# A change to a kernel

A Trainium2 kernel in Tile for eight cores. Each change is traced through the code before it is run; then its result is given, and at the end why.

## The inputs

From the reference program:

~~~python
D_MODEL = 1024
BATCH = 1
SEQ = 1024
DEPTH = 2
CTX_LEN = 256
GRID_W = 64
EPS = 1e-6
SSD_HEADS = 16
SSD_HEAD_DIM = 64
SSD_WIDTH = SSD_HEADS * SSD_HEAD_DIM
SSD_GROUPS = 2
SSD_STATE = 128
SSD_CONV = 5
SSD_CHUNK = 128
SSD_XBC = SSD_WIDTH + 2 * SSD_GROUPS * SSD_STATE
DT_MIN = 0.001
DT_MAX = 0.1
ATT_HEADS = 8
ATT_KV_HEADS = 2
ATT_HEAD_DIM = 64
ATT_WIDTH = ATT_HEADS * ATT_HEAD_DIM
ATT_KV_WIDTH = ATT_KV_HEADS * ATT_HEAD_DIM
WINDOW = 128
ATT_BLOCK = 128
ROPE_BASE = 10000.0
CONV_WIDTH = 512
CONV_KERNEL = 31
MIX_WIDTH = SSD_WIDTH + ATT_WIDTH + CONV_WIDTH
IN_SIZES = (SSD_XBC, SSD_WIDTH, 2 * SSD_HEADS, ATT_WIDTH, ATT_KV_WIDTH, ATT_KV_WIDTH, ATT_WIDTH, 2 * CONV_WIDTH, CONV_WIDTH)
IN_WIDTH = sum(IN_SIZES)
kernel_name = 'hybrid_ssd_swa_conformer_prefix_block'
_drawn_inputs = setup_float32
def setup_float32(seed: int = 0) -> dict:
    key = jax.random.key(0)
    ks = jax.random.split(key, 24)
    f32 = jnp.float32
    def nrm(k, shape, s):
        return jax.random.normal(k, shape, f32) * s
    u = jax.random.uniform(ks[10], (DEPTH, 2, SSD_HEADS), f32)
    dt0 = jnp.exp(u * (math.log(DT_MAX) - math.log(DT_MIN)) + math.log(DT_MIN))
    return {
        'x': nrm(ks[0], (BATCH, SEQ, D_MODEL), 1.0),
        'c': nrm(ks[1], (BATCH, D_MODEL), 1.0),
        'ctx': nrm(ks[2], (BATCH, CTX_LEN, D_MODEL), 1.0),
        'c_ctx': nrm(ks[3], (D_MODEL,), 1.0),
        'w_mod': nrm(ks[4], (DEPTH, D_MODEL, 3 * D_MODEL), 0.5 * D_MODEL ** -0.5),
        'b_mod': nrm(ks[5], (DEPTH, 3 * D_MODEL), 0.02),
        'norm_w': 1.0 + nrm(ks[6], (DEPTH, D_MODEL), 0.02),
        'w_in': nrm(ks[7], (DEPTH, D_MODEL, IN_WIDTH), D_MODEL ** -0.5),
        'ssd_conv_w': nrm(ks[8], (DEPTH, SSD_CONV, SSD_XBC), SSD_CONV ** -0.5),
        'ssd_conv_b': nrm(ks[9], (DEPTH, SSD_XBC), 0.02),
        'ssd_dt_bias': dt0 + jnp.log(-jnp.expm1(-dt0)),
        'ssd_a_log': jnp.log(jax.random.uniform(ks[11], (DEPTH, 2, SSD_HEADS), f32, 1.0, 16.0)),
        'ssd_d': 1.0 + nrm(ks[12], (DEPTH, SSD_HEADS), 0.1),
        'ssd_norm_w': 1.0 + nrm(ks[13], (DEPTH, SSD_WIDTH), 0.02),
        'attn_sink': nrm(ks[14], (DEPTH, ATT_HEADS), 0.5),
        'conv_dw_w': nrm(ks[15], (DEPTH, CONV_KERNEL, CONV_WIDTH), CONV_KERNEL ** -0.5),
        'conv_dw_b': nrm(ks[16], (DEPTH, CONV_WIDTH), 0.02),
        'conv_ln_w': 1.0 + nrm(ks[17], (DEPTH, CONV_WIDTH), 0.02),
        'conv_ln_b': nrm(ks[18], (DEPTH, CONV_WIDTH), 0.02),
        'conv_pw_w': nrm(ks[19], (DEPTH, CONV_WIDTH, CONV_WIDTH), CONV_WIDTH ** -0.5),
        'conv_pw_b': nrm(ks[20], (DEPTH, CONV_WIDTH), 0.02),
        'w_out': nrm(ks[21], (DEPTH, MIX_WIDTH, D_MODEL), MIX_WIDTH ** -0.5),
        'final_norm_w': 1.0 + nrm(ks[22], (D_MODEL,), 0.02),
    }
def setup_float32(seed=0):
    import zlib
    import numpy as np
    out = dict(_drawn_inputs(seed))
    spreads = {}
    factors = {'ctx': 4.62,
     'norm_w': 6.397,
     'ssd_conv_b': 6.573,
     'ssd_d': 5.122,
     'ssd_norm_w': 8.0,
     'attn_sink': 8.0,
     'conv_dw_b': 8.0,
     'conv_ln_w': 8.0,
     'conv_ln_b': 8.0,
     'conv_pw_b': 8.0,
     'final_norm_w': 2.815}
    for name, (base, spread) in spreads.items():
        noise = np.random.default_rng([zlib.crc32(name.encode()), seed]).standard_normal(out[name].shape)
        drawn = base * np.exp(spread * noise) if base else spread * noise
        out[name] = jnp.asarray(drawn.astype(out[name].dtype))
    for name, factor in factors.items():
        out[name] = (out[name] * factor).astype(out[name].dtype)
    return out
def setup_inputs():
    return {k: jnp.asarray(v).astype(jnp.bfloat16) for k, v in setup_float32(0).items()}
~~~

## The kernel

This version passes the check below. Parts that the changes do not touch are left out, as marked.

~~~python
import numpy as np
import ml_dtypes
import concourse.bass as bass
from concourse import mybir
F32 = mybir.dt.float32
BF = mybir.dt.bfloat16
HF = mybir.dt.float16
AF = mybir.ActivationFunctionType
OP = mybir.AluOpType
AX = mybir.AxisListType
GROUPS = [list(range(8))]
EPS = 1e-6
BIG = -1e30
W8 = ("core_a", "core_b", "hbm")
O_X, O_B, O_C, O_Z, O_DT, O_Q, O_K, O_V, O_AG, O_VAL, O_GT, O_CG = (
    0, 1024, 1280, 1536, 2560, 2592, 3104, 3232, 3360, 3872, 4384, 4896)
def input_shard_spec():
    return {
        "x": (None, W8, None),
        "ctx": (None, W8, None),
        "w_mod": (None, None, W8),
        "b_mod": (None, W8),
# ... lines 23 to 54 left out
def kernel(tc, ins, outs):
    nc = tc.nc
    V, A, G, PE = nc.vector, nc.scalar, nc.gpsimd, nc.tensor
# ... lines 58 to 65 left out
    with st:
        P = st.enter_context(tc.tile_pool(name="persist", bufs=1))
        W = st.enter_context(tc.tile_pool(name="weights", bufs=1))
        WK = st.enter_context(tc.tile_pool(name="work", bufs=2))
        PS = st.enter_context(tc.tile_pool(name="psum", bufs=2, space=bass.MemoryType.PSUM))
        def mm():
            return PS.tile([128, 512], F32, name="mm", tag="mm", bufs=2)
        def bigp():
            return PS.tile([128, 1024], F32, name="bigp", tag="big", bufs=2)
        def smp(dt=F32, n=512):
            return PS.tile([128, n], dt, name="smp", tag="sm", bufs=2)
        flip = [0]
        def evac(out_, in_):
            flip[0] ^= 1
            if flip[0]:
                V.tensor_copy(out_, in_)
            else:
                A.copy(out_, in_)
        cst = P.tile([128, 11 * 128 + 64], BF, name="cst")
        rope = P.tile([128, 2048], HF, name="rope")
        idf = P.tile([128, 128], F32, name="idf")
        x_tok = WK.tile([128, 1024], BF, name="x_tok", tag="pre_x", bufs=1)
        c_tok = WK.tile([32, 1024], BF, name="c_tok", tag="bsend", bufs=1)
        crow = P.tile([38, 128], BF, name="crow")
        prow = P.tile([128, 2, 128], BF, name="prow")
        prowa = P.tile([16, 2, 128], BF, name="prowa")
        NSM = 16
        SM = 2 * 256
        rowt = WK.tile([1, SM + 2 * NSM], BF, name="rowt", tag="cv_b", bufs=1)
        wmod = [WK.tile([128, 8, 384], BF, name="wmod0", tag="sts", bufs=1), W.tile([128, 8, 384], BF, name="wmod1", tag="wo")]
# ... lines 96 to 99 left out
        def load_mod(l):
            for h in range(2):
                nc.sync.dma_start(out=wmod[l][:, 4 * h:4 * h + 4, :],
                                  in_=ins["w_mod"][l].rearrange("(k p) c -> p k c", p=128)[:, 4 * h:4 * h + 4, :])
# ... lines 104 to 146 left out
        def load_win_a(l):
            w = W.tile([128, 8, 516], BF, name="win", tag="win")
            src = ins["w_in"][l].rearrange("(k p) c -> p k c", p=128)
            off = 0
            for start, n in [(pid * 16 + O_B + 128 * i, 16) for i in range(4)] + [
                    (grp * 64 + O_V, 64), (pid * 2 + O_DT, 2), (pid * 2 + O_DT + 16, 2)]:
                nc.sync.dma_start(out=w[:, :, off:off + n], in_=src[:, :, bass.ds(start, n)])
                off += n
            return w
        wd = {"dt0": 128, "q": 132, "k": 196, "x": 260, "val": 388, "gt": 452}
        def load_win_b(l, w, hall):
            src = ins["w_in"][l].rearrange("(k p) c -> p k c", p=128)
            for nm, start, n in (
                ("q", pid * 64 + O_Q, 64), ("k", grp * 64 + O_K, 64), ("x", pid * 128 + O_X, 128),
                ("val", pid * 64 + O_VAL, 64), ("gt", pid * 64 + O_GT, 64),
            ):
                if hall is not None:
                    after(w[0:1, 0, wd[nm]:wd[nm] + 2].bitcast(F32), hall[0:1, 0, 0, 0:2].bitcast(F32))
                nc.sync.dma_start(out=w[:, :, wd[nm]:wd[nm] + n], in_=src[:, :, bass.ds(start, n)])
        def after(dst, src):
            V.tensor_copy(dst, src)
        def load_gates(l, gate_):
            src = ins["w_in"][l].rearrange("(k p) c -> p k c", p=128)
            wz = W.tile([128, 8, 1024], BF, name="wz", tag="wz")
            wag = W.tile([128, 8, 512], BF, name="wag", tag="wag")
            wcg = W.tile([128, 8, 512], BF, name="wcg", tag="wcg")
            for w, o, n in ((wcg, O_CG, 512), (wag, O_AG, 512), (wz, O_Z, 1024)):
                if gate_ is not None:
                    after(w[0:1, 0, 0:2].bitcast(F32), gate_[0:1, 0, 0:2].bitcast(F32))
                nc.sync.dma_start(out=w[:], in_=src[:, :, o:o + n])
            return wz, wag, wcg
        def load_out(l, gate_):
            wpw = W.tile([128, 4, 512], BF, name="wpw", tag="wpw")
            wo = W.tile([128, 16, 1024], BF, name="wo", tag="wo")
            if gate_ is not None:
                after(wo[0:1, 0, 0:2].bitcast(F32), gate_[0:1, 0, 0:2].bitcast(F32))
                after(wpw[0:1, 0, 0:2].bitcast(F32), gate_[0:1, 0, 0:2].bitcast(F32))
            nc.sync.dma_start(out=wpw[:], in_=ins["conv_pw_w"][l].rearrange("(s p) c -> p s c", p=128))
            nc.sync.dma_start(out=wo[:], in_=ins["w_out"][l].rearrange("(k p) c -> p k c", p=128))
            return wpw, wo
        load_params()
        wins = [load_win_a(0)]
        IDN = cst[:, 0:128]
        idh = P.tile([128, 128], HF, name="idh")
        V.tensor_copy(idh[:], IDN)
        V.tensor_copy(idf[:], IDN)
        onesf = P.tile([128, 128], F32, name="onesf")
        V.memset(onesf[:], 1.0)
        ONES = cst[:, 128:256]
        UF = cst[:, 256:384]
        UB = cst[:, 384:512]
        MF = cst[:, 512:640]
        M4 = cst[:, 512:1024]
        MB = cst[:, 768:896]
        PERM = cst[:, 1024:1152]
        O512 = cst[:, 1152:1280]
        O1024 = cst[:, 1280:1408]
        STK = cst[:, 1408:1472]
        p = smp(BF, 128)
        PE.transpose(p[:, 0:38], crow[:], IDN[0:38, 0:38])
        ccol = P.tile([128, 38], F32, name="ccol")
        V.tensor_copy(ccol[:], p[:, 0:38])
        cth = P.tile([128, 16], F32, name="cth")
        cs2 = P.tile([128, 16], HF, name="cs2")
# ... lines 211 to 215 left out
        def bcast(out_ap, in_ap, **kw):
            with tc.collective(replica_groups=GROUPS, shared_outs=[out_ap], sems=1) as cc:
                (recv,) = cc.sems
                inc = cc.remote_dma_broadcast_einops(out_ap, in_ap, remote_sem=recv, **kw)
                cc.wait_inc(recv, inc, acquire=[out_ap])
                return cc.last_trigger.ins
        def modulation(l, pool, tag):
            modc = WK.tile([128, 6], F32, name="modc", tag="modc", bufs=1)
            modsb = WK.tile([6, 128], F32, name="modsb", tag="modsb", bufs=1)
            modall = pool.tile([6, 8, 128], F32, name="modall", tag=tag, bufs=1)
# ... lines 226 to 237 left out
        def modulation_rows(l):
            modall = modalls[l]
            p = smp(F32, 48)
            for t in range(8):
                PE.transpose(p[:, 6 * t:6 * t + 6], modall[:, t, :], idf[0:6, 0:6])
            m = P.tile([128, 24, 2], F32, name=f"mod{l}")
            V.tensor_copy(m[:].rearrange("p t c -> p (t c)"), p[:, 0:48])
            mods[l] = m
            a = P.tile([128, 8, 2], F32, name=f"asc{l}")
            V.tensor_scalar(a[:], m[:, 8:16, :], 1.0, None, OP.add)
            V.tensor_tensor(a[:], a[:], ccol[:, 16 + 8 * l:24 + 8 * l].unsqueeze(2).broadcast_to([128, 8, 2]), OP.mult)
            Asc[l] = a
        xT = P.tile([128, 8, 160], F32, name="xT")
# ... lines 251 to 265 left out
        def rstd_dve(out_, in_, n):
            xx = WK.tile([128, 160], F32, name="nx", tag="nx", bufs=2)
            tt = WK.tile([128, 160], F32, name="nt", tag="nt", bufs=2)
            xx, tt = xx[:, 0:n], tt[:, 0:n]
            V.tensor_scalar(xx, in_, EPS, None, OP.add)
            V.tensor_scalar(tt.bitcast(I32), xx.bitcast(I32), 1, None, OP.logical_shift_right)
            V.tensor_scalar(out_.bitcast(I32), tt.bitcast(I32), -1.0, 1597463007.0, OP.mult, OP.add)
            for _ in range(2):
                V.tensor_tensor(tt, out_, out_, OP.mult)
                V.scalar_tensor_tensor(tt, tt, -0.5, xx, OP.mult, OP.mult)
                V.scalar_tensor_tensor(out_, tt, 1.5, out_, OP.add, OP.mult)
        def tok_stat(ps, col, sqk, w, n, first, lasts):
            PE.matmul(ps[:, col:col + 1], lhsT=sqk[:, 0:128], rhs=w, start=first, stop=lasts, skip_group_check=True)
            if n == 160:
                PE.matmul(ps[:, col + 1:col + 2], lhsT=sqk[:, 32:160], rhs=w, start=False, stop=lasts,
                          skip_group_check=True)
        def tok_bcast(r, col, n, psum=None):
            dgr = WK.tile([128, 160], F32, name="dgr", tag="dgr", bufs=2)
            V.tensor_scalar(dgr[:, 0:128], idf[:], r[:, col:col + 1], None, OP.mult)
            if n == 160:
                V.tensor_scalar(dgr[:, 128:160], idf[:, 96:128], r[:, col + 1:col + 2], None, OP.mult)
            ps = (psum or smp)()
            PE.matmul(ps[:, 0:n], lhsT=onesf[:], rhs=dgr[:, 0:n], start=True, stop=True)
            return ps[:, 0:n]
        def rms_sq(k, n, sq, ps):
            A.activation(sq[:, k, 0:n], xT[:, k, 0:n], AF.Square)
            tok_stat(ps, 0, sq[:, k, :], O1024[:, 0:1], n, k == 0, k == 7)
        def rms_fin(n, ps):
            r = WK.tile([128, 4], F32, name="rtok", tag="rtok")
            rstd_dve(r[:, 0:2], ps[:, 0:2], 2)
            rb = tok_bcast(r, 0, n)
            xn = WK.tile([128, 8, 160], F32, name="xn", tag="ent", bufs=1)
            for h in range(4):
                V.tensor_tensor(xn[:, 2 * h:2 * h + 2, 0:n], xT[:, 2 * h:2 * h + 2, 0:n],
                                rb.unsqueeze(1).broadcast_to([128, 2, n]), OP.mult)
            return xn
        sq = WK.tile([128, 8, 160], BF, name="sq", tag="py", bufs=1)
# ... lines 303 to 307 left out
        sml = P.tile([128, 32], F32, name="sml")
        rowh = P.tile([128, 512], BF, name="rowh")
        G.memset(rowh[:], 0.0)
        def params_a():
            for l in range(2):
                p = smp(BF, 128)
                PE.transpose(p[:, 0:16], prowa[:, l, :], IDN[0:16, 0:16])
                t = P.tile([128, 16], F32, name=f"prma{l}")
# ... lines 316 to 321 left out
            for l in range(2):
                o = 16 * l
                t = P.tile([128, 4], F32, name=f"aneg{l}")
# ... lines 325 to 327 left out
                s8 = P.tile([128, 1], F32, name=f"sink8{l}")
# ... lines 329 to 332 left out
        def params_b():
            for l in range(2):
                p = smp(BF, 128)
                PE.transpose(p[:], prow[:, l, :], IDN)
                t = P.tile([128, 128], F32, name=f"prm{l}")
                V.tensor_copy(t[:], p[:])
                prm[l] = t
        def make_diags_a(l):
            dg = W.tile([128, 5, 128], BF, name="dg", tag="dg")
            db = W.tile([128, 3, 2, 64], BF, name="db", tag="db")
# ... lines 343 to 353 left out
        def make_diags_b(l):
            dw = W.tile([128, 17, 2, 64], BF, name="dw", tag="dw")
            G.memset(dw[:, 16, 0, :], 0.0)
            G.memset(dw[:, 0, 1, :], 0.0)
            for j in range(16):
                G.tensor_scalar(dw[:, j, 0, :], STK, prm[l][:, 92 + j:93 + j], 0.5, OP.mult, OP.mult)
                G.tensor_scalar(dw[:, j + 1, 1, :], STK, prm[l][:, 31 + j:32 + j], 0.5, OP.mult, OP.mult)
            return (dw,)
        def silu_gate(ps, out_, n, factor=0.5):
            th = WK.tile([128, 512], HF, name="th", tag="th", bufs=3)
            t = th[:, 0:n]
            A.activation(t, ps, AF.Tanh, scale=0.5)
            V.tensor_scalar(t, t, 1.0, factor, OP.add, OP.mult)
            V.tensor_tensor(out_, t, ps, OP.mult)
        qT = P.tile([128, 1280], HF, name="qT")
        kT = P.tile([128, 1280], HF, name="kT")
# ... lines 370 to 373 left out
        for l in range(2):
            last = l == 1
            NT = 128 if last else 160
            win = wins[l]
            hs = WK.tile([128, 8, 160], HF, name="hs", tag="hs", bufs=1)
# ... lines 379 to 385 left out
                        (V if eng == "V" else G).tensor_scalar(hs[:, k, a:b], xn[:, k, a:b], Asc[l][:, k, c:c + 1],
                                                               mods[l][:, k, c:c + 1], OP.mult, OP.add)
            hall = WK.tile([128, 8, 8, 160], HF, name="hall", tag="hall", bufs=1)
# ... lines 389 to 398 left out
            def gate(w, tiles, factor, nm):
                g = WK.tile([128, tiles, 160], HF, name=nm, tag=nm, bufs=1)
                for t in range(tiles):
                    ps = mm()
                    for k in range(8):
                        PE.matmul(ps[:, 0:NT], lhsT=w[:, k, 128 * t:128 * t + 128], rhs=hs[:, k, 0:NT],
                                  start=(k == 0), stop=(k == 7))
                    silu_gate(ps[:, 0:NT], g[:, t, 0:NT], NT, factor=factor)
                return g
# ... lines 408 to 412 left out
            hctx = WK.tile([128, 8, 256], HF, name="hctx", tag="ent", bufs=1)
# ... lines 414 to 416 left out
            def proj(col, m, blk, ps):
                for k in range(8):
                    if blk < 2:
                        rhs = hall[:, 4 * blk:4 * blk + 4, k, 0:128]
                        o = ps[0:m, 0:512].rearrange("p (a b) -> p a b", a=4)
                    else:
                        rhs = hctx[:, k, :]
                        o = ps[0:m, 0:256]
                    PE.matmul(o, lhsT=win[:, k, col:col + m], rhs=rhs, start=(k == 0), stop=(k == 7))
            blks = (0, 1, 2)
            vb = WK.tile([128, 1280], HF, name="vb", tag="vb", bufs=1)
            pbc = WK.tile([128, 643], HF, name="pbc", tag="pbc", bufs=1)
# ... lines 429 to 444 left out
            thb = WK.tile([128, 640], HF, name="thb", tag="pt")
            A.activation(thb[:], cps[:, 0:640], AF.Tanh)
            bsend = WK.tile([64, 1280], HF, name="bsend", tag="bsend", bufs=1)
# ... lines 448 to 452 left out
            bca = WK.tile([128, 4, 1280], HF, name="bca", tag="sts", bufs=1)
            bcast(bca[:], bsend[:], repeat="R (i c) f -> S (R c) i f", sizes={"i": 4})
            bc = {nm: WK.tile([128, 1280], HF, name=f"cv_{nm}", tag=f"cv_{nm}", bufs=1) for nm in ("b", "c")}
            V.tensor_copy(bc["b"][:], bca[:, bass.ds(grp, 1), :].rearrange("p a t -> p (a t)"))
            V.tensor_copy(bc["c"][:], bca[:, bass.ds(grp + 2, 1), :].rearrange("p a t -> p (a t)"))
            if not last:
                with tc.issue_after(bcmm.ins):
                    params_b()
# ... lines 461 to 469 left out
            dtt = WK.tile([128, 10, 4], F32, name="dtt", tag="dtt", bufs=1)
            ps = smp()
            for c in range(10):
                for k in range(8):
# ... lines 474 to 476 left out
            V.tensor_tensor(dtt[:], ps[:, 0:40].rearrange("p (c f) -> p c f", c=10),
                            sml[:, 16 * l:16 * l + 4].unsqueeze(1).broadcast_to([128, 10, 4]), OP.add)
            tab = WK.tile([128, 10, 4], F32, name="tab", tag="tab", bufs=1)
            A.activation(tab[:], dtt[:], AF.Abs)
            A.activation(tab[:], tab[:], AF.Exp, scale=-1.0)
            A.activation(tab[:], tab[:], AF.Ln, bias=1.0)
            V.scalar_tensor_tensor(dtt[:].rearrange("p c q -> p (c q)"), dtt[:].rearrange("p c q -> p (c q)"), 0.0,
                                   tab[:].rearrange("p c q -> p (c q)"), OP.max, OP.add)
            ldt = WK.tile([128, 10, 4], F32, name="ldt", tag="ldt", bufs=1)
            V.tensor_scalar(ldt[:], dtt[:], 1e-18, None, OP.max)
            A.activation(ldt[:], ldt[:], AF.Ln)
            dah = WK.tile([128, 10, 4], HF, name="dah", tag="dah", bufs=1)
            V.tensor_tensor(dah[:], dtt[:], aneg[l][:].unsqueeze(1).broadcast_to([128, 10, 4]), OP.mult)
            va = WK.tile([128, 10, 66], HF, name="va", tag="va", bufs=1)
            G.memset(va[:, :, 64:66], 1.0)
            for g0, gn in ((2, 8), (0, 2)):
                p = smp(HF, 1024)
                for i in range(gn):
                    PE.transpose(p[:, 128 * i:128 * i + 128], vb[:, 128 * (g0 + i):128 * (g0 + i) + 128], idh[:])
                V.tensor_copy(va[:, g0:g0 + gn, 0:64],
                              p[:, 0:128 * gn].rearrange("p (c f) -> p c f", f=128)[:, :, 64:128])
            qk = WK.tile([128, 1280], HF, name="qk", tag="bt", bufs=1)
            for blk in blks:
                ps = mm()
                proj(wd["q"], 128, blk, ps)
                if blk == 2:
                    if not last:
                        A.copy(qT[0:64, 0:256], ps[0:64, 0:256])
                    V.tensor_copy(kT[0:64, 0:256], ps[64:128, 0:256])
                    continue
                o = 256 + 512 * blk
                A.copy(qk[:, o:o + 512], ps[:, 0:512])
                p2 = smp()
                PE.matmul(p2[:], lhsT=PERM, rhs=qk[:, o:o + 512], start=True, stop=True)
                rt = WK.tile([128, 2, 512], F32, name="rt", tag="rt", bufs=1)
                t1, t2 = rt[:, 0, :], rt[:, 1, :]
                V.tensor_tensor(t1, qk[:, o:o + 512], rope[:, 512 * blk:512 * blk + 512], OP.mult)
                V.tensor_tensor(t2, p2[:], rope[:, 1024 + 512 * blk:1024 + 512 * blk + 512], OP.mult)
                V.tensor_tensor(qT[0:64, o:o + 512], t1[0:64, :], t2[0:64, :], OP.add)
                V.tensor_tensor(kT[0:64, o:o + 512], t1[64:128, :], t2[64:128, :], OP.add)
            pre = {}
            for nm in ("x",):
                t = WK.tile([128, 1288], HF, name=f"pre_{nm}", tag=f"pre_{nm}", bufs=1)
# ... lines 520 to 522 left out
                for blk in blks:
                    if last and blk == 2 and nm == "c":
                        continue
                    ps = mm()
                    proj(wd[nm], 128, blk, ps)
                    o, n = {0: (262, 512), 1: (774, 512), 2: (2, 256)}[blk]
                    evac(t[:, o:o + n], ps[:, 0:n])
                pre[nm] = t
            pa = WK.tile([128, 8, 160], HF, name="pa", tag="pa", bufs=1)
            attn_blocks = list(range(8)) + ([] if last else [8, 9])
            ob_ = {}
            def attend(ai, nb):
# ... lines 535 to 544 left out
                if nw:
                    k0 = 256 + 128 * win_keys[0]
                    PE.matmul(s[:, 512:512 + 128 * nw], lhsT=qb, rhs=kT[:, k0:k0 + 128 * nw], start=True, stop=False)
                    for b in win_keys:
                        if b != nb:
                            j = win_keys.index(b)
                            PE.matmul(s[:, 512 + 128 * j:640 + 128 * j], lhsT=IDN, rhs=(MF if b < nb else MB),
                                      start=False, stop=(b == max(x for x in win_keys if x != nb)))
                PE.matmul(s[:, 256:512], lhsT=qb, rhs=kT[:, 0:256], start=True, stop=True)
                mx = WK.tile([128, 1], F32, name="mx", tag="mx", bufs=4)
                V.tensor_reduce(mx[:], s[:, 256:256 + nk], AX.X, OP.max)
                mb16 = WK.tile([128, 1], BF, name="mb16", tag="mb16", bufs=4)
                V.tensor_tensor(mb16[:], mx[:], sink8[l][:], OP.max)
                dgm = WK.tile([128, 128], BF, name="dgm", tag="dgm", bufs=3)
                V.tensor_scalar(dgm[:], IDN, mb16[:], -1.0, OP.mult, OP.mult)
                es = WK.tile([128, 1], F32, name="es", tag="es", bufs=4)
                A.activation(es[:], mb16[:], AF.Exp, scale=-0.125, bias=sml[:, 16 * l + 10:16 * l + 11])
                sT = bigp()
                for j in range(nw + 2):
                    o = 256 + 128 * j
                    kk = (256 + 128 * win_keys[j - 2]) if j >= 2 else 128 * j
                    PE.matmul(sT[:, o:o + 128], lhsT=kT[:, kk:kk + 128], rhs=qb, start=(j in (0, 2)), stop=False,
                              skip_group_check=True)
                    if j >= 2 and win_keys[j - 2] != nb:
                        PE.matmul(sT[:, o:o + 128], lhsT=IDN, rhs=(MB if win_keys[j - 2] < nb else MF),
                                  start=False, stop=False, skip_group_check=True)
                for a, b in ((0, 2), (2, nw + 2)):
                    if b > a:
                        PE.matmul(sT[:, 256 + 128 * a:256 + 128 * b].rearrange("p (j t) -> p j t", t=128), lhsT=ONES,
                                  rhs=dgm[:].unsqueeze(1).broadcast_to([128, b - a, 128]), start=False, stop=True,
                                  skip_group_check=True)
                pt = WK.tile([128, 640], HF, name="pt", tag="pt")
                A.activation(pt[:, 0:nk], sT[:, 256:256 + nk], AF.Exp, scale=0.125)
                pv = smp()
                for j in range(nw + 2):
                    c = (2 + win_keys[j - 2]) if j >= 2 else j
                    PE.matmul(pv[:, 0:66], lhsT=pt[:, 128 * j:128 * j + 128], rhs=va[:, c, :],
                              start=(j == 0), stop=(j == nw + 1))
                den = WK.tile([128, 1], F32, name="den", tag="den", bufs=4)
                V.tensor_tensor(den[:], pv[:, 64:65], es[:], OP.add)
                V.reciprocal(den[:], den[:])
                if ai % 2 == 0:
                    ob_[0] = WK.tile([128, 128], HF, name="ob", tag="ob", bufs=2)
                ob = ob_[0]
                V.tensor_scalar(ob[:, 64 * (ai % 2):64 * (ai % 2) + 64], pv[:, 0:64], den[:], None, OP.mult)
                if ai % 2:
                    po = smp(HF, 128)
                    PE.transpose(po[:], ob[:], idh[:])
                    for h in range(2):
                        b = nb - 1 + h
                        if b < 8:
                            evac(pa[0:64, b, 0:128], po[64 * h:64 * h + 64, :])
                        else:
                            j = 4 * (b - 8)
                            evac(pa[0:64, j:j + 4, 128:160], po[64 * h:64 * h + 64, :].rearrange("p (a b) -> p a b", a=4))
            first = 3
            for ai, nb in enumerate(attn_blocks[:first]):
                attend(ai, nb)
            def base(c):
                return 128 * c if c < 2 else 260 + 128 * (c - 2)
            pc = smp(F32, 128)
            for d, u in ((0, UF), (1, UB)):
                PE.matmul(pc[:, 20 * d:20 * d + 20].rearrange("p (c h) -> p c h", c=10), lhsT=u,
                          rhs=dah[:, :, 2 * d:2 * d + 2], start=True, stop=True)
            PE.matmul(pc[:, 64:104], lhsT=ONES, rhs=dah[:].rearrange("p c q -> p (c q)"), start=True, stop=True)
            nb_ = WK.tile([128, 10, 4], F32, name="nbias", tag="nbias", bufs=1)
            for d in range(2):
                V.tensor_tensor(nb_[:, :, 2 * d:2 * d + 2], ldt[:, :, 2 * d:2 * d + 2],
                                pc[:, 20 * d:20 * d + 20].rearrange("p (c h) -> p c h", c=10), OP.subtract)
            wst = WK.tile([128, 10, 4], F32, name="wst", tag="wst", bufs=1)
            V.tensor_tensor(wst[:], pc[:, 64:104].rearrange("p (c q) -> p c q", c=10), nb_[:], OP.add)
            wsx = WK.tile([128, 10, 4], BF, name="wsx", tag="wsx", bufs=1)
            A.activation(wsx[:], wst[:], AF.Exp)
            dec = WK.tile([128, 10, 4], F32, name="dec", tag="dec", bufs=1)
            A.activation(dec[:].rearrange("p c q -> p (c q)"), pc[:, 64:104], AF.Exp)
            ecs = WK.tile([128, 10, 4], F32, name="ecs", tag="ecs", bufs=1)
            for d in range(2):
                A.activation(ecs[:, :, 2 * d:2 * d + 2], pc[:, 20 * d:20 * d + 20].rearrange("p (c h) -> p c h", c=10),
                             AF.Exp)
            order = {0: list(range(10)), 1: [1, 0] + list(range(9, 1, -1))}
            dsc = WK.tile([128, 4, 10], F32, name="dsc", tag="dsc", bufs=1)
            G.memset(dsc[:, :, 0:1], 0.0)
# ... lines 627 to 631 left out
            dsw = WK.tile([128, 4, 64, 10], HF, name="dsw", tag="dsw", bufs=1)
            G.tensor_copy(dsw[:], dsc[:].unsqueeze(2).broadcast_to([128, 4, 64, 10]))
            xs = WK.tile([128, 10, 128], HF, name="xs", tag="xs", bufs=1)
            bt = WK.tile([128, 10, 128], HF, name="bt", tag="bt", bufs=1)
            brow = {"x": rowh[:, 256 * l:256 * l + 128]}
            def finish_conv(ps, n, dst):
                th = WK.tile([128, 512], HF, name="th", tag="th", bufs=3)
                A.activation(th[:, 0:n], ps[:, 0:n], AF.Tanh)
                V.scalar_tensor_tensor(dst, th[:, 0:n], 1.0, ps[:, 0:n], OP.add, OP.mult)
            def conv_x():
                for g0, gn in ((0, 2), (2, 4), (6, 4)):
                    ps = mm()
                    for i in range(gn):
                        b0 = base(g0 + i)
                        for k in range(5):
                            PE.matmul(ps[:, 128 * i:128 * i + 128], lhsT=pre["x"][:, b0 + k:b0 + k + 128], rhs=dg[:, k, :],
                                      start=(k == 0), stop=False)
                        PE.matmul(ps[:, 128 * i:128 * i + 128], lhsT=ONES, rhs=brow["x"], start=False, stop=True)
                    finish_conv(ps, 128 * gn, xs[:, g0:g0 + gn, :].rearrange("p c t -> p (c t)"))
            conv_x()
            xd = WK.tile([128, 10, 128], HF, name="xd", tag="rt", bufs=1)
            for c in range(10):
                G.tensor_tensor(xd[:, c, :].rearrange("p (h e) -> p h e", h=2),
                                xs[:, c, :].rearrange("p (h e) -> p h e", h=2),
                                sml[:, 16 * l + 8:16 * l + 10].unsqueeze(2).broadcast_to([128, 2, 64]), OP.mult)
            for g0, gn in ((0, 2), (2, 4), (6, 4)):
                p = PS.tile([128, 512], HF, name="btp", tag="mm", bufs=2)
                for i in range(gn):
                    c = g0 + i
                    PE.transpose(p[:, 128 * i:128 * i + 128], bc["b"][:, 128 * c:128 * c + 128], idh[:])
                evac(bt[:, g0:g0 + gn, :].rearrange("p c t -> p (c t)"), p[:, 0:128 * gn])
            ent = WK.tile([128, 4, 64, 10], BF, name="ent", tag="ent", bufs=1)
            sts = WK.tile([128, 4, 64, 10], F32, name="sts", tag="sts", bufs=1)
            for c in range(10):
                xw = WK.tile([128, 4, 64], BF, name="xw", tag="xw", bufs=3)
                xv = xs[:, c, :].rearrange("p (h e) -> p h e", h=2)
                for d in range(2):
                    poolop = (G if d else V).tensor_tensor(xw[:, 2 * d:2 * d + 2, :], xv,
                                    wsx[:, c, 2 * d:2 * d + 2].unsqueeze(2).broadcast_to([128, 2, 64]), OP.mult)
                p = mm()
                PE.matmul(p[:, 0:256], lhsT=bt[:, c, :], rhs=xw[:].rearrange("p q e -> p (q e)"), start=True, stop=True)
                for d in range(2):
                    A.copy(sts[:, 2 * d:2 * d + 2, :, order[d].index(c)],
                           p[:, 128 * d:128 * d + 128].rearrange("p (q e) -> p q e", q=2))
            hd = WK.tile([128, 664], HF, name="hd", tag="hd", bufs=1)
            for a, b in ((0, 8), (136, 144), (656, 664)):
                G.memset(hd[:, a:b], 0.0)
            if last:
                G.memset(hd[:, 8:136], 0.0)
            hdst = {0: (144, 512), 1: (144 + 256, 512), 2: (8, 256)}
            for blk in blks:
                if last and blk == 2:
                    continue
                ps = mm()
                proj(wd["val"], 128, blk, ps)
                d0, n = hdst[blk]
                th = WK.tile([128, 512], HF, name="th", tag="th", bufs=3)
                A.activation(th[0:64, 0:n], ps[64:128, 0:n], AF.Tanh, scale=0.5)
                for po in range(2):
                    V.scalar_tensor_tensor(hd[64 * po:64 * po + 64, d0:d0 + n // 2], th[0:64, po:n:2], 1.0,
                                           ps[0:64, po:n:2], OP.add, OP.mult)
            for q in range(4):
                V.tensor_tensor_scan(ent[:, q].rearrange("p e c -> p (e c)"),
                                     dsw[:, q].rearrange("p e c -> p (e c)"),
                                     sts[:, q].rearrange("p e c -> p (e c)"), 0.0, OP.mult, OP.add)
            for ai, nb in enumerate(attn_blocks[first:]):
                attend(first + ai, nb)
            if not last:
                modulation(1, WK, "mod1")
                outs_w[0] = load_out(0, None)
                modulation_rows(1)
                wins.append(load_win_a(1))
                load_win_b(1, wins[1], None)
            for n, b0 in ([] if last else [(128, 8)]) + [(512, 144)]:
                ps = mm()
                for s in range(17):
                    PE.matmul(ps[:, 0:n], lhsT=dw[:, s, :, :].rearrange("p a c -> p (a c)"),
                              rhs=hd[:, b0 + s - 8:b0 + s - 8 + n], start=(s == 0), stop=(s == 16))
                for po in range(2):
                    srcp = ps[64 * po:64 * po + 64, 0:n].rearrange("p (a b) -> p a b", a=8)
                    dst = pa[64:128, :, po:128:2] if n == 512 else pa[64:128, :, 128 + po:160:2]
                    V.tensor_scalar(dst, srcp, pr[64 * po:64 * po + 64, 67:68], None, OP.add)
            pb = WK.tile([128, 10240], HF, name="pb", tag="hall", bufs=1)
            def sub(o, tiles, dt=HF):
                v = pb[:, o:o + tiles * 160 * (2 if dt == F32 else 1)]
                if dt != HF:
                    v = v.bitcast(dt)
                return v.rearrange("p (k t) -> p k t", k=tiles)
            ra = sub(0, 8)
            if last:
                bcast(ra[:, :, 0:128], pa[:, :, 0:128], rearrange="R p S f -> S p R f")
            else:
                bcast(ra[:], pa[:], rearrange="R p S f -> S p R f")
            if not last:
                wz, wag, wcg = gates_w[l]
                gcg = gate(wcg, 4, 0.25, "gcg")
                gag = gate(wag, 4, 0.5, "gag")
                gz = gate(wz, 8, 0.5, "gz")
                gates_w.append(load_gates(1, None))
                with tc.issue_after(poolop.ins):
                    diags[1] = make_diags_a(1)
                    diags[1] += make_diags_b(1)
            if last:
                x2 = WK.tile([128, 1024], F32, name="x2", tag="mod1", bufs=1)
                gbc = WK.tile([128, 1024], F32, name="gbc", tag="sts", bufs=1)
                fwb = WK.tile([128, 1024], BF, name="fwb", tag="vb", bufs=1)
                gfh = WK.tile([128, 16], HF, name="gfh", tag="gfh", bufs=1)
                V.tensor_copy(gfh[:, 0:8], mods[l][:, 16:24, 0])
                V.tensor_copy(gfh[:, 8:16], prm[0][:, 68:76])
                for h in range(2):
                    for dst, kind in ((x2, 0), (gbc, 1), (fwb, 2)):
                        ps = mm()
                        for j in range(4):
                            d = 4 * h + j
                            o = ps[:, 128 * j:128 * j + 128]
                            if kind == 0:
                                PE.transpose(o, xT[:, d, 0:128], idf[:])
                            else:
                                c = 8 * (kind - 1) + d
                                PE.matmul(o, lhsT=gfh[:, c:c + 1].broadcast_to([128, 128]), rhs=IDN, start=True, stop=True)
                        evac(dst[:, 512 * h:512 * h + 512], ps[:])
            py = WK.tile([128, 8, 160], BF, name="py", tag="py", bufs=1)
            for c in (range(2, 10) if last else range(10)):
                ck = slice(128 * c, 128 * c + 128)
                cs = mm()
                yp = smp()
                for q in range(4):
                    PE.matmul(cs[:, 128 * q:128 * q + 128], lhsT=dah[:, c, q:q + 1].broadcast_to([128, 128]),
                              rhs=(UF if q < 2 else UB), start=(q == 0), stop=False, skip_group_check=True)
                PE.matmul(cs[:], lhsT=IDN, rhs=M4, start=False, stop=True, skip_group_check=True)
                PE.matmul(yp[:, 128:256], lhsT=bc["b"][:, ck], rhs=bc["c"][:, ck], start=True, stop=True)
                cbs = WK.tile([128, 128], BF, name="cbs", tag="cbs")
                V.tensor_copy(cbs[:], yp[:, 128:256])
                sl = [order[d].index(c) for d in range(2)]
                for d in range(2):
                    if sl[d]:
                        PE.matmul(yp[:, 256 + 128 * d:384 + 128 * d].rearrange("p (h e) -> p h e", h=2),
                                  lhsT=bc["c"][:, ck], rhs=ent[:, 2 * d:2 * d + 2, :, sl[d] - 1], start=True, stop=True)
                e4 = WK.tile([128, 4, 128], BF, name="e4", tag="e4")
                for q in range(4):
                    A.activation(e4[:, q, :], cs[:, 128 * q:128 * q + 128], AF.Exp, bias=nb_[:, c, q:q + 1])
                m4 = WK.tile([128, 4, 128], BF, name="m4", tag="m4")
                V.tensor_tensor(m4[:], e4[:], cbs[:].unsqueeze(1).broadcast_to([128, 4, 128]), OP.mult)
                for q in range(4):
                    h = q % 2
                    PE.matmul(yp[:, 64 * h:64 * h + 64], lhsT=m4[:, q, :], rhs=xs[:, c, 64 * h:64 * h + 64],
                              start=(q == 0), stop=False, skip_group_check=True)
                PE.matmul(yp[:, 0:128], lhsT=idh[:], rhs=xd[:, c, :], start=False, stop=True, skip_group_check=True)
                ysb = WK.tile([128, 128], BF, name="ysb", tag="ysb")
                ys1 = WK.tile([128, 128], F32, name="ys1", tag="ys1")
                A.copy(ys1[:], yp[:, 0:128])
                for h in range(2):
                    e = slice(64 * h, 64 * h + 64)
                    cur = ys1[:, e]
                    used = [d for d in range(2) if sl[d]]
                    for d in used:
                        dst = ysb[:, e] if d == used[-1] else ys1[:, e]
                        V.scalar_tensor_tensor(dst, yp[:, 256 + 128 * d + 64 * h:320 + 128 * d + 64 * h],
                                               ecs[:, c, 2 * d + h:2 * d + h + 1], cur, OP.mult, OP.add)
                        cur = dst
                yt = PS.tile([128, 128], BF, name="yt", tag="mm", bufs=2)
                PE.transpose(yt[:], ysb[:], IDN)
                if c >= 2:
                    evac(py[:, c - 2, 0:128], yt[:])
                else:
                    evac(py[:, 4 * c:4 * c + 4, 128:160], yt[:].rearrange("p (a b) -> p a b", a=4))
            ry = sub(1280, 8, BF)
            if last:
                bcast(ry[:, :, 0:128], py[:, :, 0:128], rearrange="R p S f -> S p R f")
            else:
                bcast(ry[:], py[:], rearrange="R p S f -> S p R f")
            wpw, wo = outs_w[l]
            rc2 = sub(2560, 4)
            rcv = ra[64:128].rearrange("p (t h) f -> p t h f", h=2)
            for h in range(2):
                V.tensor_copy(rc2[64 * h:64 * h + 64, :, 0:NT], rcv[:, :, h, 0:NT])
            pm = bigp()
            for s in range(4):
                PE.matmul(pm[:, 0:NT], lhsT=O512, rhs=rc2[:, s, 0:NT], start=(s == 0), stop=(s == 3))
            xc = sub(3200, 4)
            V.tensor_tensor(xc[:, :, 0:NT], rc2[:, :, 0:NT], pm[:, 0:NT].unsqueeze(1).broadcast_to([128, 4, NT]),
                            OP.subtract)
            sq2 = sub(3840, 4, BF)
# ... lines 815 to 818 left out
            rl = WK.tile([128, 4], F32, name="rtok", tag="rtok")
            rstd_dve(rl[:, 0:NT // 64 - 1 if last else 2], pv2[:, 0:NT // 64 - 1 if last else 2], 1 if last else 2)
            rb = tok_bcast(rl, 0, NT, bigp)
            V.tensor_tensor(xc[:, :, 0:NT], xc[:, :, 0:NT], rb.unsqueeze(1).broadcast_to([128, 4, NT]), OP.mult)
            for s in range(4):
                V.tensor_scalar(xc[:, s, 0:NT], xc[:, s, 0:NT], pr[:, 47 + s:48 + s], pr[:, 51 + s:52 + s],
                                OP.mult, OP.add)
            tl = sub(4480, 4)
            A.activation(tl[:, :, 0:NT], xc[:, :, 0:NT], AF.Tanh, scale=0.5)
            V.scalar_tensor_tensor(xc[:, :, 0:NT], tl[:, :, 0:NT], 1.0, xc[:, :, 0:NT], OP.add, OP.mult)
            b2 = WK.tile([128, 4], F32, name="b2", tag="b2", bufs=1)
            V.tensor_scalar(b2[:], pr[:, 63:67], 2.0, None, OP.mult)
            oc = sub(5120, 4)
            pwp = bigp()
            for t in range(4):
                ps = pwp[:, 256 * t:256 * t + 256]
                for s in range(4):
                    PE.matmul(ps[:, 0:NT], lhsT=wpw[:, s, 128 * t:128 * t + 128], rhs=xc[:, s, 0:NT],
                              start=(s == 0), stop=(s == 3))
                V.scalar_tensor_tensor(oc[:, t, 0:NT], ps[:, 0:NT], b2[:, t:t + 1], gcg[:, t, 0:NT], OP.add, OP.mult)
            oa = sub(5760, 4)
            rav = ra[0:64].rearrange("p (t h) f -> p t h f", h=2)
# ... lines 841 to 845 left out
            oy = WK.tile([128, 8, 160], HF, name="oy", tag="pre_x", bufs=1)
            pg = smp()
            for g in range(2):
                gs = slice(4 * g, 4 * g + 4)
                V.tensor_tensor(gy[:, gs, 0:NT], ry[:, gs, 0:NT], gz[:, gs, 0:NT], OP.mult)
                A.activation(sq3[:, gs, 0:NT], gy[:, gs, 0:NT], AF.Square)
                for s in range(4):
                    tok_stat(pg, 2 * g, sq3[:, 4 * g + s, :], O512[:, 0:1], NT, g == 0 and s == 0, s == 3)
            rg = WK.tile([128, 4], F32, name="rtok", tag="rtok")
            gcols = (0, 2)
            if last:
                for c in gcols:
                    rstd_dve(rg[:, c:c + 1], pg[:, c:c + 1], 1)
# ... lines 859 to 864 left out
            srcs = [(8 + t, oa[:, t, 0:NT]) for t in range(4)] + [(12 + t, oc[:, t, 0:NT]) for t in range(4)]
            if last:
                accl = bigp()
                for h in range(2):
                    for i, (wi, o) in enumerate(srcs):
                        PE.matmul(accl[:, 512 * h:512 * h + 512], lhsT=o, rhs=wo[:, wi, 512 * h:512 * h + 512],
                                  start=(i == 0), stop=False)
            else:
                acc = [bigp(), bigp()]
                def acc_ap(d):
                    o = 512 * (d % 4 // 2) + 160 * (d % 2)
                    return acc[d // 4][:, o:o + NT]
                for d in range(8):
                    for i, (wi, o) in enumerate(srcs):
                        PE.matmul(acc_ap(d), lhsT=wo[:, wi, 128 * d:128 * d + 128], rhs=o,
                                  start=(d % 2 == 0 and i == 0), stop=False, skip_group_check=True)
            if last:
                break
            sq = WK.tile([128, 8, 160], BF, name="sq", tag="py", bufs=1)
            ps = smp()
            for d in range(8):
                a = acc_ap(d)
                for s in range(8):
                    PE.matmul(a, lhsT=wo[:, s, 128 * d:128 * d + 128], rhs=oy[:, s, 0:NT], start=False, stop=(s == 7),
                              skip_group_check=True)
                V.scalar_tensor_tensor(xT[:, d, 0:128], a[:, 0:128], mods[l][:, 16 + d, 0:1], xT[:, d, 0:128],
                                       OP.mult, OP.add)
                if not last:
                    V.scalar_tensor_tensor(xT[:, d, 128:160], a[:, 128:160], mods[l][:, 16 + d, 1:2], xT[:, d, 128:160],
                                           OP.mult, OP.add)
                rms_sq(d, NT, sq, ps)
            xn = rms_fin(NT, ps)
        fo = WK.tile([128, 1024], BF, name="fo", tag="bsend", bufs=1)
        ss = WK.tile([128, 4], F32, name="ss", tag="rtok")
        thf = WK.tile([128, 512], HF, name="thf", tag="th", bufs=3)
        for h in range(2):
            c = slice(512 * h, 512 * h + 512)
            for s in range(8):
                PE.matmul(accl[:, c], lhsT=oy[:, s, 0:128], rhs=wo[:, s, c], start=False, stop=(s == 7))
            V.tensor_tensor(gbc[:, c], accl[:, c], gbc[:, c], OP.mult)
            V.tensor_tensor(x2[:, c], x2[:, c], gbc[:, c], OP.add)
            A.activation(thf[:, 0:512], x2[:, c], AF.Square, accum_out=ss[:, h:h + 1])
        V.tensor_tensor(ss[:, 2:3], ss[:, 0:1], ss[:, 1:2], OP.add)
        V.tensor_scalar(ss[:, 2:3], ss[:, 2:3], 1.0 / 1024, None, OP.mult)
        rstd_dve(ss[:, 3:4], ss[:, 2:3], 1)
        for h in range(2):
            c = slice(512 * h, 512 * h + 512)
            V.scalar_tensor_tensor(fo[:, c], x2[:, c], ss[:, 3:4], fwb[:, c], OP.mult, OP.mult)
        fall = WK.tile([128, 8, 1024], BF, name="fall", tag="hall", bufs=1)
# ... lines 914 to 916 left out
~~~

## The check

Each version is built for the chip and then run in the instruction-level simulator with its race detector on. The run must end, and the outputs must be finite and agree with the reference within bounds. A version can fail by a data race, a semaphore race, a deadlock, NaN or inf, wrong values, a read of memory that it has not written, or a refusal by the build. The simulator fills memory that was never written with NaN and refuses most reads of bytes that still belong to an earlier tile. Tile gives a tile its slot at its first write; tiles of one tag take their slots in the order in which the code first writes them, while other ready work may be reordered; a deadlock over slots is found when the kernel is built. The race detector takes semaphore waits and drains, with what follows from them, as order. Queue order serves between TensorE's matmuls and transposes, except in the row-tile case below; on another engine it does not order a compute instruction's write after an earlier compute instruction's read, whatever the distance. It also counts as data races, when nothing orders them, two engines on one PSUM bank and 32-partition quadrant, reads included; two matmuls from different row tiles of one tiling mode into one bank and quadrant; and two Pool instructions in which different Q7 cores both read or both write the same 16 partitions, the cores being counted from each operand's start partition. A wait on an engine's compute instruction covers its earlier compute instructions. Most reads of SBUF or PSUM bytes last written under another tensor's name are refused, padding included.

## Change 1, to the kernel above

~~~diff
--- before.py
+++ after.py
@@ -660,6 +660,13 @@
                     c = g0 + i
                     PE.transpose(p[:, 128 * i:128 * i + 128], bc["b"][:, 128 * c:128 * c + 128], idh[:])
                 evac(bt[:, g0:g0 + gn, :].rearrange("p c t -> p (c t)"), p[:, 0:128 * gn])
+            cbs = WK.tile([128, 10, 128], BF, name="cbs", tag="cbs", bufs=1)
+            for g0, gn in ((2, 4), (6, 4)) if last else ((0, 2), (2, 4), (6, 4)):
+                p = mm()
+                for i in range(gn):
+                    ck = slice(128 * (g0 + i), 128 * (g0 + i) + 128)
+                    PE.matmul(p[:, 128 * i:128 * i + 128], lhsT=bc["b"][:, ck], rhs=bc["c"][:, ck], start=True, stop=True)
+                evac(cbs[:, g0:g0 + gn, :].rearrange("p c t -> p (c t)"), p[:, 0:128 * gn])
             ent = WK.tile([128, 4, 64, 10], BF, name="ent", tag="ent", bufs=1)
             sts = WK.tile([128, 4, 64, 10], F32, name="sts", tag="sts", bufs=1)
             for c in range(10):
@@ -694,6 +701,21 @@
                 V.tensor_tensor_scan(ent[:, q].rearrange("p e c -> p (e c)"),
                                      dsw[:, q].rearrange("p e c -> p (e c)"),
                                      sts[:, q].rearrange("p e c -> p (e c)"), 0.0, OP.mult, OP.add)
+            off = WK.tile([128, 10, 4, 64], HF, name="off", tag="sts", bufs=1)
+            for c0 in range(2 if last else 0, 10, 2):
+                p = mm()
+                for c in (c0, c0 + 1):
+                    for d in range(2):
+                        i = order[d].index(c)
+                        if i:
+                            PE.matmul(p[:, 256 * (c - c0) + 128 * d:256 * (c - c0) + 128 * d + 128]
+                                      .rearrange("p (h e) -> p h e", h=2), lhsT=bc["c"][:, 128 * c:128 * c + 128],
+                                      rhs=ent[:, 2 * d:2 * d + 2, :, i - 1], start=True, stop=True)
+                lo, hi = (2, 6) if c0 == 0 else (0, 8)
+                V.tensor_tensor(off[:, c0:c0 + 2].rearrange("p c q e -> p (c q) e")[:, lo:hi, :],
+                                p[:].rearrange("p (c e) -> p c e", e=64)[:, lo:hi, :],
+                                ecs[:, c0:c0 + 2, :].rearrange("p c q -> p (c q)")[:, lo:hi].unsqueeze(2)
+                                .broadcast_to([128, hi - lo, 64]), OP.mult)
             for ai, nb in enumerate(attn_blocks[first:]):
                 attend(first + ai, nb)
             if not last:
@@ -733,7 +755,7 @@
                     diags[1] += make_diags_b(1)
             if last:
                 x2 = WK.tile([128, 1024], F32, name="x2", tag="mod1", bufs=1)
-                gbc = WK.tile([128, 1024], F32, name="gbc", tag="sts", bufs=1)
+                gbc = WK.tile([128, 1024], F32, name="gbc", tag="dsw", bufs=1)
                 fwb = WK.tile([128, 1024], BF, name="fwb", tag="vb", bufs=1)
                 gfh = WK.tile([128, 16], HF, name="gfh", tag="gfh", bufs=1)
                 V.tensor_copy(gfh[:, 0:8], mods[l][:, 16:24, 0])
@@ -754,47 +776,28 @@
             for c in (range(2, 10) if last else range(10)):
                 ck = slice(128 * c, 128 * c + 128)
                 cs = mm()
-                yp = smp()
                 for q in range(4):
                     PE.matmul(cs[:, 128 * q:128 * q + 128], lhsT=dah[:, c, q:q + 1].broadcast_to([128, 128]),
                               rhs=(UF if q < 2 else UB), start=(q == 0), stop=False, skip_group_check=True)
                 PE.matmul(cs[:], lhsT=IDN, rhs=M4, start=False, stop=True, skip_group_check=True)
-                PE.matmul(yp[:, 128:256], lhsT=bc["b"][:, ck], rhs=bc["c"][:, ck], start=True, stop=True)
-                cbs = WK.tile([128, 128], BF, name="cbs", tag="cbs")
-                V.tensor_copy(cbs[:], yp[:, 128:256])
-                sl = [order[d].index(c) for d in range(2)]
-                for d in range(2):
-                    if sl[d]:
-                        PE.matmul(yp[:, 256 + 128 * d:384 + 128 * d].rearrange("p (h e) -> p h e", h=2),
-                                  lhsT=bc["c"][:, ck], rhs=ent[:, 2 * d:2 * d + 2, :, sl[d] - 1], start=True, stop=True)
                 e4 = WK.tile([128, 4, 128], BF, name="e4", tag="e4")
                 for q in range(4):
                     A.activation(e4[:, q, :], cs[:, 128 * q:128 * q + 128], AF.Exp, bias=nb_[:, c, q:q + 1])
                 m4 = WK.tile([128, 4, 128], BF, name="m4", tag="m4")
-                V.tensor_tensor(m4[:], e4[:], cbs[:].unsqueeze(1).broadcast_to([128, 4, 128]), OP.mult)
+                V.tensor_tensor(m4[:], e4[:], cbs[:, c, :].unsqueeze(1).broadcast_to([128, 4, 128]), OP.mult)
+                yp = smp(F32, 128)
                 for q in range(4):
                     h = q % 2
-                    PE.matmul(yp[:, 64 * h:64 * h + 64], lhsT=m4[:, q, :], rhs=xs[:, c, 64 * h:64 * h + 64],
-                              start=(q == 0), stop=False, skip_group_check=True)
-                PE.matmul(yp[:, 0:128], lhsT=idh[:], rhs=xd[:, c, :], start=False, stop=True, skip_group_check=True)
-                ysb = WK.tile([128, 128], BF, name="ysb", tag="ysb")
-                ys1 = WK.tile([128, 128], F32, name="ys1", tag="ys1")
-                A.copy(ys1[:], yp[:, 0:128])
-                for h in range(2):
-                    e = slice(64 * h, 64 * h + 64)
-                    cur = ys1[:, e]
-                    used = [d for d in range(2) if sl[d]]
-                    for d in used:
-                        dst = ysb[:, e] if d == used[-1] else ys1[:, e]
-                        V.scalar_tensor_tensor(dst, yp[:, 256 + 128 * d + 64 * h:320 + 128 * d + 64 * h],
-                                               ecs[:, c, 2 * d + h:2 * d + h + 1], cur, OP.mult, OP.add)
-                        cur = dst
-                yt = PS.tile([128, 128], BF, name="yt", tag="mm", bufs=2)
-                PE.transpose(yt[:], ysb[:], IDN)
+                    PE.matmul(yp[64 * h:64 * h + 64, :], lhsT=xs[:, c, 64 * h:64 * h + 64], rhs=m4[:, q, :],
+                              start=(q < 2), stop=False, skip_group_check=True)
+                adds = [off[:, c, 2 * d:2 * d + 2, :].rearrange("p h e -> p (h e)") for d in range(2)
+                        if order[d].index(c)] + [xd[:, c, :]]
+                for i, o in enumerate(adds):
+                    PE.matmul(yp[:], lhsT=o, rhs=idh[:], start=False, stop=(i == len(adds) - 1), skip_group_check=True)
                 if c >= 2:
-                    evac(py[:, c - 2, 0:128], yt[:])
+                    evac(py[:, c - 2, 0:128], yp[:])
                 else:
-                    evac(py[:, 4 * c:4 * c + 4, 128:160], yt[:].rearrange("p (a b) -> p a b", a=4))
+                    evac(py[:, 4 * c:4 * c + 4, 128:160], yp[:].rearrange("p (a b) -> p a b", a=4))
             ry = sub(1280, 8, BF)
             if last:
                 bcast(ry[:, :, 0:128], py[:, :, 0:128], rearrange="R p S f -> S p R f")
~~~

### Trace

1. Hunks in order.
- (a) `cbs` becomes one [128,10,128] BF tile, tag "cbs", bufs=1. It is filled from `mm()` banks before the state loop.
- (b) New `off` [128,10,4,64] HF, tag "sts", is filled after the scans from `mm()` banks, scaled by `ecs`.
- (c) `gbc` moves from tag "sts" to "dsw".
- (d) The y loop drops `ysb`, `ys1` and `yt`. `yp` is now [128,128] F32, tag "sm", built transposed, with `off` and `xd` added through `idh`.

2. Hunk (a), indices.
- Layer 0 groups are (0,2), (2,4), (6,4). The last layer omits (0,2), and its y loop is `range(2, 10)`, so every `cbs[:, c, :]` read has been written.
- Each matmul is a closed start/stop group on its own 128 columns. A later start clears bits in the bank but not data, and nothing accumulates afterwards.
- `evac` reads 256 or 512 F32 columns into a contiguous BF run.
- Layer 1's first write of `cbs` needs layer 0's m4 reads, which come earlier in the code.

3. Hunk (b), which columns exist?
- c0=0, c=0: `order[0].index(0)`=0 skips d=0; `order[1].index(0)`=1 writes columns 128:256 from ent slot 0.
- c=1: d=0 has index 1 and writes 256:384; d=1 has index 0 and is skipped.
- Written units of 64 are therefore 2..5, and `lo, hi = (2, 6)` reads exactly those.
- c0=2: d=0 indices are 2 and 3; d=1 indices are 9 and 8. All eight units are written.
- c0=8: d=0 gives 8, 9 and d=1 gives 3, 2. Full.
- Unit 2d+h matches `ecs[:, c, 2d+h]`.
- The multiply has one PSUM input and one SBUF input, with an SBUF output, which VectorE allows.

4. Slots of "sts". The sequence in a layer is `bca`, `sts`, `off`. The four scans read `sts` before the first `off` write. Layer 1's `bca` follows the last read of `off` in layer 0's y loop. `off` takes 5120 bytes of a 10240-byte slot. Would `gbc` have collided? It is written before the y loop and lives to the end, so it is moved to "dsw", whose last readers are those same scans. It needs 4096 of 5120 bytes. No cycle.

5. Space. Removed: `cbs` 2x256, `ysb` 2x256, `ys1` 2x512, in all 2048. Added: 2560. Growth is 512 bytes per partition. Printed tiles with 32-byte padding come before the change to:
- weights 84288 (win 8256, wz 16384, wag 8192, wcg 8192, wpw 4096, wo 32768, dg 1280, db 768, dw 4352);
- persistent about 23040;
- work about 104992, led by hall 20480 and sts 10240.
That is about 212320, and 212832 after, against about 208 KiB. It is close but fits on the printed lines. Unseen tiles prevent a full total, so no refusal can be asserted. PSUM stays at 2+4+2 banks.

6. Hunk (d), PSUM accumulation in `yp`.
- q=0 writes partitions 0:64 with start, clearing quadrants 0 and 1. q=1 writes 64:128 with start, clearing quadrants 2 and 3.
- q=2 and q=3 accumulate on the same halves. The full-width adds then find all bits set on all 128 columns and add.
- Could two matmuls conflict? All contract over 128 partitions, so only the column tile differs (0 and 64); the row tile is the same. The output start partition sets the column tile, as the Trainium skill's TensorE page states. No conflict.

7. Orientation. out[e,t] = sum over s of xs[s,e]·m4[s,q,t] is the transpose of the removed form. `lhsT=o, rhs=idh` gives out[he,t]=o[t,he] for `off` and `xd`. c=0 adds `off[:,0,2:4]` and c=1 adds `off[:,1,0:2]`; both were written in step 3. `evac` then takes F32 `yp` into BF `py`, in the same shapes the removed `yt` used.

8. Removed instructions. The `ysb` transpose carried an ordering from V to PE. Now PE reads `off` and `m4`, both tiles written by V, and the tile dependencies cover them. `yp` is read by a single `evac`, so no two engines read the bank together.

9. Dtypes: does `off` fit its type? Formerly the inter-chunk term stayed F32 in PSUM, was multiplied by `ecs` and added into F32 `ys1`, and only the result went to BF `ysb`. Now `V.tensor_tensor(off[...], p..., ecs..., OP.mult)` rounds to HF, whose largest finite value is 65504. The surrounding chain (`ent`, `m4`, `cbs`, `py`, `ry`) is BF, which has F32's exponent range. The magnitude has to be worked out.

10. Magnitude.
- `'norm_w': 6.397` scales hs to a spread of about 6.4. `w_in` has spread D_MODEL^-0.5, so x, B, C and raw dt projections have spread about 6.4. The 5-tap convolution has spread 5^-0.5 and keeps it.
- silu of such values has mean about 2.5, and the largest of 64 head columns is about 16.
- C·B over SSD_STATE=128 is about 128 x 2.5² = 800, with spread about 220.
- dt is softplus of a spread-6.4 value: near 0 half the time, about 5 on the rest, with 10 to 15 in the tail.

11. Does decay save it? The state leaving a chunk holds roughly dt·x·B of its last large-dt token. `ecs` is near 1 for leading positions of the next chunk whose dt is near 0, which is common when raw dt is strongly negative.
- A typical peak column: 5 x 16 x 800 = 64000, already at the limit.
- Tail: 10 x 16 x 1000 = 160000.
- With 16 heads, two directions, eight sequence chunks (and two context chunks) and two layers, hundreds of boundaries are tried, so crossing 65504 is all but certain.
- Any scaling inside the unprinted make_diags_a lines is not visible. The printed `(tanh+1)*u` form in `finish_conv` gives the full silu.

12. Consequence. An out-of-range HF entry becomes inf; the Trainium skill does not say that VectorE output saturates. `PE.matmul(yp[:], lhsT=o, rhs=idh[:])` then multiplies inf by the identity's zeros, which gives NaN across that head column for all 128 tokens. `py` carries it through the broadcast to the cores that take that chunk's tokens, and the group norm spreads it. If the conversion saturated instead, the values would merely be wrong.

13. Weighing. Indices, PSUM bits, tags and ordering close. The space total is tight but open only through unseen tiles. The leading fault is the HF range of `off`, driven by the inputs and independent of schedule. The forecast is inf, then NaN, first in layer 0, with wrong values as the lesser alternative.

Verdict before the run: it produces NaN or inf (chance of passing: 24 in 100).

### Result

The version produced NaN or inf.

~~~text
concourse.bass_interp.WorkerFailure: Worker process crashed during simulation: 1 (exit code 1), 2 (exit code 1), 3 (exit code 1), 4 (exit code 1), 5 (exit code 1), 6 (exit code 1), 7 (exit code 1), 8 (exit code 1)
Worker 1 raised bass_rust.NonfiniteError: the PE array's copy of I-1796's weights has 13 nonfinite elements, 0.079345703125%
(The other workers' errors are in this exception's `raised`, and on stderr.)
~~~

## Trying a fix

Steps 9 to 12 found it. Worker 1's 13 nonfinite elements are 0.079345703125% of 128 x 128 weights, the size of `lhsT=o` from `off`. Its HF is the faulty choice: `off` needs F32's exponent range, and BF supplies it in the same 5120 bytes. `xd` predates the change.

~~~diff
--- before.py
+++ after.py
@@ -702,5 +702,5 @@
                                      dsw[:, q].rearrange("p e c -> p (e c)"),
                                      sts[:, q].rearrange("p e c -> p (e c)"), 0.0, OP.mult, OP.add)
-            off = WK.tile([128, 10, 4, 64], HF, name="off", tag="sts", bufs=1)
+            off = WK.tile([128, 10, 4, 64], BF, name="off", tag="sts", bufs=1)
             for c0 in range(2 if last else 0, 10, 2):
                 p = mm()
~~~

BF holds values far beyond 65504, so the weights stay finite, and the identity product is exact. A BF `lhsT` with an HF `rhs` is already used in `proj`. Bytes, slots and order are unchanged. The new risk is one more BF rounding of the inter-chunk term, of the same size as those of `ent`, `m4` and `py`. A second fault hidden behind the early stop, such as a race, is possible but none is seen. Chance of passing: 87 in 100.

The patched version passed the check.

The run confirms that the message goes once `off` is `BF`, and that outputs stay within the check's bounds; it was not run on a chip. The patch cures the fault, with no order added, and gives up three mantissa bits of the stored inter-chunk term. An `F32` `off` added through `idf` would fill the 10240-byte "sts" slot exactly; no run tested that. The check passed the whole change, not each hunk alone.

## Why change 1 failed

The rule is float arithmetic: a finite F32 value beyond what a half float can hold has no finite nearby value in `HF`. Before the change the term never took that type: `V.scalar_tensor_tensor` read `yp` in F32 PSUM, scaled it by `ecs`, and rounded only the sum to BF.

On a chip the kernel would be harmed too (not run): HF cannot hold these values. An inf meets the zeros of `idh` and becomes NaN; a clamp would alter the inter-chunk term.

The trace in hindsight. Steps 9 to 11 decided it. Step 12's "NaN across that head column for all 128 tokens" is too broad: it holds only where the column has two or more infs. With a single inf, the sum at the token where `idh` holds 1 is inf, and the other 127 tokens become NaN. The simulator also stopped at the PE array's copy of the weights, before any such product.

The magnitudes in steps 10 and 11 (64000, 160000, "all but certain") were estimates, resting partly on the unprinted `make_diags_a` scaling. The result and the pass of the patched version confirm the overflow, not those figures. They settle step 12's doubt for the simulator: the values became nonfinite. The space total in step 5 was left open there, and the build accepted it.

To carry over. When a change stores in `HF` a term that was held before in F32 or BF, bound its largest value against 65504 using the reference's input scales.
